# A change to a kernel

A Trainium2 kernel in raw Bass. Each change is traced through the code before it is run; then its result is given, and at the end why.

## The inputs

From the reference program:

~~~python
D_MODEL = 1024
BATCH = 1
SEQ = 512
DEPTH = 1
DEC_BATCH = 8
DEC_SEQ = 4
PAST_LEN = 1024
PAGE_SIZE = 128
D_CONV = D_MODEL // 2
CONV_GROUPS = 8
CONV_W = 3
N_HEADS = 4
HEAD_DK = 64
HEAD_DV = 2 * HEAD_DK
D_ATTN = N_HEADS * HEAD_DV
D_MIX = D_CONV + D_ATTN
D_IN = 3 * D_CONV + 3 * D_ATTN
N_MEM = 256
MEM_HEADS = 4
MEM_DH = D_MODEL // MEM_HEADS
D_FF = 2816
FFN_W = 3
REL_BUCKETS = 32
REL_MAX_EXACT = 16
REL_MAX_DIST = 128
Q_BLOCK = 128
EPS = 1e-6
NEG = -1e30
kernel_name = "hymba_conv_diffattn_decoder_step"
~~~

The reference program's inputs, by name, type and shape:

~~~text
x_prompt: float32 [1, 512, 1024]
x_sample: float32 [8, 4, 1024]
mem_prompt: float32 [1, 256, 1024]
cache_k: float32 [1, 80, 128, 4, 128]
cache_v: float32 [1, 80, 128, 4, 128]
page_table: int32 [8, 8]
state_conv_mix: float32 [1, 8, 2, 512]
state_conv_ffn: float32 [1, 8, 2, 5632]
cache_mem_k: float32 [1, 8, 256, 4, 256]
cache_mem_v: float32 [1, 8, 256, 4, 256]
rel_bias: float32 [32, 4]
norm_mix_w: float32 [1, 1024]
w_in: float32 [1, 1024, 3072]
conv_mix_w: float32 [1, 3, 512]
conv_mix_b: float32 [1, 512]
lambda_q1: float32 [1, 64]
lambda_k1: float32 [1, 64]
lambda_q2: float32 [1, 64]
lambda_k2: float32 [1, 64]
subln_w: float32 [1, 128]
w_out: float32 [1, 1024, 1024]
norm_cross_w: float32 [1, 1024]
norm_mem_w: float32 [1, 1024]
w_cq: float32 [1, 1024, 1024]
w_ckv: float32 [1, 1024, 2048]
w_co: float32 [1, 1024, 1024]
norm_ffn_w: float32 [1, 1024]
w_up: float32 [1, 1024, 5632]
conv_ffn_w: float32 [1, 3, 5632]
conv_ffn_b: float32 [1, 5632]
w_down: float32 [1, 2816, 1024]
norm_final_w: float32 [1024]
~~~

## The kernel

This version passes the check below. Parts that the changes do not touch are left out, as marked.

~~~python
from contextlib import ExitStack
import numpy as np
import concourse.bass as bass
from concourse import mybir
F32 = mybir.dt.float32
F32R = mybir.dt.float32r
I32 = mybir.dt.int32
ALU = mybir.AluOpType
ACT = mybir.ActivationFunctionType
AX = mybir.AxisListType
P = 128
D_MODEL, SEQ, DEC_BATCH, DEC_SEQ, PAST, PAGE = 1024, 512, 8, 4, 1024, 128
D_CONV, HEADS, DK, DV, N_MEM, D_FF, BUCKETS = 512, 4, 64, 128, 256, 2816, 32
MEM_DH = D_MODEL // HEADS
EPS, NEG = 1e-6, -1e30
LAM_INIT = 0.2
KT = D_MODEL // P
CT = D_CONV // P
FT = D_FF // P
HALF_P, HALF_S = SEQ // 2, DEC_BATCH * DEC_SEQ // 2
HALF = HALF_P + HALF_S
TOK = 2 * HALF
BLOCK = [0, P, HALF + HALF_S, HALF + HALF_S + P]
NPAGES = PAST // PAGE
GROUPS, GB = 2, 4
FFN_GROUPS = [range(0, 8), range(8, 15), range(15, 22)]
DIST = 384
W_RING, W_HI_RING = 4, 3
C_PAGE_RING = 8
VEC_ROWS = 5 * KT + 3 * CT + CT + 1
V_MIX, V_CROSS, V_MEM, V_FFN, V_FINAL = 0, KT, 2 * KT, 3 * KT, 4 * KT
V_CW, V_CB, V_SUB = 5 * KT, 5 * KT + 3 * CT, 5 * KT + 4 * CT
def bucket_onehot():
    import math
    m = np.zeros((BUCKETS + 1, DIST), np.float32)
    for col in range(DIST):
        n = col - (P - 1)
        if n < 0:
            m[BUCKETS, col] = 1.0
            continue
        big = 16 + int(np.float32(np.log(np.float32(max(n, 1) / 16.0))) / np.float32(math.log(8.0)) * 16) if n >= 16 else n
        m[min(big, BUCKETS - 1), col] = 1.0
    return m
def row_columns():
    m = np.zeros((P, 5), np.float32)
    for r in range(P):
        if r % 32 < 16:
            m[r, (r % 32) // DEC_SEQ] = 1.0
        else:
            m[r, 4] = 1.0
    return m
OUT_AND_KEYS = [("out", n) for n in range(5)]
OUT_AND_KEYS += [("mem", 0), ("out", 5), ("mem", 1), ("out", 6), ("mem", 2), ("out", 7)]
OUT_AND_KEYS += [("mem", n) for n in range(3, KT)]
FFN_ORDER = []
# ... lines 56 to 65 left out
    tiles = []
    def add(phase, kind, i, weight, row0, rows, col):
        tiles.append(dict(phase=phase, kind=kind, i=i, weight=weight, row0=row0, kt=rows // P,
                          col=col, first=all(w["phase"] != phase for w in tiles), n=len(tiles)))
# ... lines 70 to 76 left out
        for j, kind in ((1, "gc"), (2, "u"), (0, "gb")):
# ... lines 78 to 86 left out
    for phase, kind, i in FFN_ORDER:
# ... lines 88 to 93 left out
TILES = make_tiles()
TILE = {(t["phase"], t["kind"], t["i"]): t["n"] for t in TILES}
FIRST_BY_HALF, AFTER_IN = TILE["in", "gb", 0], TILE["out", "add", 0]
BY_HALF = range(FIRST_BY_HALF, AFTER_IN)
VALUES = range(TILE["mem", "value", 0], TILE["mem", "value", KT - 1] + 1)
def make_schedule():
    s = []
    def tile(phase, kind, i):
        s.append(("tile", TILE[phase, kind, i]))
    first, second, third = (TILE["in", "q", h] for h in range(3))
    def block(k, *steps):
        s.extend([("apply", "in", k), *steps, ("part", first, k)])
# ... lines 106 to 121 left out
    s += [("near",), ("q_blocks",), ("new_bias",)]
    def keys(g, kq):
        return [("k_score", g, kq, h) for h in range(HEADS)]
    beside = [keys(0, kq) for kq in range(4)]
    beside[3] += [("s_soft", 0), ("s_scale", 0)]
    beside.append([("s_turn", 0)])
    beside += [[("v_out", h - 1), ("s_pv", 0, h - 1)] for h in range(1, HEADS + 1)]
    beside.append([("s_new", 0), ("s_norm", 0), ("conv", 0, 0), ("conv", 0, 1)] + keys(1, 0) + [("conv", 0, 2)])
    tiles = [("in", kind, h) for kind in ("k", "v") for h in range(HEADS)] + [("in", "gc", 0), ("in", "u", 0)]
    for f, steps in zip(tiles, beside, strict=True):
        tile(*f)
        s.extend(steps)
    units = [(i, h) for i in range(SEQ // P) for h in range(HEADS)]
    behind_scores = {t: [t] for t in range(len(units) + 1)}
    behind_scores[2] = [("mix_lo", 0), 2]
    behind_scores[3] = [("s_scale", 1), 3]
    behind_scores[8] = [("mix_lo", 1), 8]
    behind_scores[14] = [("mix_lo", 2), 14]
    at_end = {0: keys(1, 1), 1: [("mix", 0)] + keys(1, 2), 2: keys(1, 3) + [("s_soft", 1)], 3: [("s_turn", 1)],
              4: [("s_pv", 1, 0)], 5: [("s_pv", 1, 1), ("conv", 1, 0), ("conv", 1, 1)], 6: [("s_pv", 1, 2), ("conv", 1, 2)],
              7: [("s_pv", 1, 3), ("s_new", 1), ("mix", 1)], 8: [("p_out", 0), ("s_norm", 1)], 9: [("s_out", 0)],
              10: [("s_out", 1)], 11: [("conv", 2, 0), ("conv", 2, 1)], 12: [("conv", 2, 2), ("p_out", 1)],
              13: [("mix", 2)], 16: [("p_out", 2)]}
    def beside_unit(steps):
        for step in steps:
            if isinstance(step, tuple):
                s.append(step)
                continue
            n, half = FIRST_BY_HALF + step // 2, step % 2
            if half == 0:
                s.append(("split", n + 2))
            s.append(("unit", n, half))
            if half:
                s.append(("tile", n))
    for u in range(len(units) + 2):
        if 0 <= u - 1 < len(units):
            s.append(("p_mix", *units[u - 1]))
        if u < len(units):
            s.append(("p_score", *units[u]))
        if 3 <= u < len(units) + 3 and units[u - 3][1] == HEADS - 1:
            s.append(("p_scale", units[u - 3][0]))
        beside_unit(behind_scores.get(u, []))
        if 0 <= u - 1 < len(units):
            s.append(("p_turn", *units[u - 1]))
        if 0 <= u - 2 < len(units):
            s.append(("p_pv", *units[u - 2]))
            if units[u - 2][1] == HEADS - 1:
                s += [("p_norm", units[u - 2][0]), ("p_eps", units[u - 2][0])]
        beside_unit(at_end.get(u, []))
    last = 2 * len(BY_HALF)
    beside_unit([last - 3, ("p_scale", 3), ("conv", 3, 0), ("conv", 3, 1), last - 2, ("conv", 3, 2), ("p_out", 3),
                 last - 1, ("mix", 3), ("mix_lo", 3)])
    s += [("part", n, k) for n in (AFTER_IN, AFTER_IN + 1) for k in range(CT - 1)]
    s += [("squares", k, "mem") for k in range(KT)]
    for phase, n in OUT_AND_KEYS:
        tile(phase, "add" if phase == "out" else "mem", n)
        if phase == "out":
            s.append(("squares", n - 1, "x") if n else ("norm", "mem"))
# ... lines 180 to 193 left out
    units = [(hp, i) for hp in range(2) for i in range(4)]
# ... lines 195 to 221 left out
    for phase, kind, n in FFN_ORDER:
        if (phase, n) == ("down2", 0):
            s += [("half_tile", TILE[phase, kind, 0]), ("half_tile", TILE[phase, kind, 1])]
# ... lines 225 to 238 left out
SCHEDULE = make_schedule()
HALVED = {step[1] for step in SCHEDULE if step[0] == "half_tile"}
PARTS = {n: sum(step[:2] == ("part", n) for step in SCHEDULE) for n in range(len(TILES))}
FILLS = {
# ... lines 243 to 250 left out
Y_PARTS = [(0, 4), (4, 7), (7, KT)]
def number_fills():
    count = dict(S0=0, S1=0, Y0=0, SB=0, T0=0, T1=0)
    out, held = [], {}
    def use(slot):
        count[slot] += 1
        return slot, count[slot] - 1
    for step in SCHEDULE:
        kind = step[0]
        uses = [use(slot) for slot in FILLS.get(kind, [])]
# ... lines 261 to 271 left out
            count["S1"] -= 1
            uses = uses[:1]
        if kind == "s_pv":
            if step[2] == 0:
                held["s", step[1]] = use("SB" if step[1] else "S1")
            uses = [held["s", step[1]]]
        if kind in ("s_new", "s_norm"):
            uses = [held["s", step[1]]]
        if kind == "p_pv":
            if step[2] == 0:
                held["p", step[1]] = use("T1")
            uses = [held["p", step[1]]]
        if kind in ("p_norm", "p_scale"):
# ... lines 285 to 302 left out
NUMBERED = number_fills()
PAGE_GROUPS = [(step[1], "k" if step[0] == "k_score" else "v", step[2]) for step in SCHEDULE
               if (step[0] == "k_score" and step[3] == 0) or step[0] == "s_pv"]
PAGE_AREA = [0, 1, 2, 0, 1, 2, 0, 1] + [0, 1] * 4
PAGE_TURN = [PAGE_AREA[:j].count(area) for j, area in enumerate(PAGE_AREA)]
PAGE_LATER = [next((k for k in range(j + 1, len(PAGE_AREA)) if PAGE_AREA[k] == area), None)
              for j, area in enumerate(PAGE_AREA)]
def page_place(n):
    return PAGE_AREA[n // (2 * GB)], n % (2 * GB), PAGE_TURN[n // (2 * GB)]
def self_page(g, cache, kq, b, pg):
    first = PAGE_GROUPS.index((g, cache, kq)) * 2 * GB
    return first + (pg * GB + b if cache == "v" else 2 * b + pg)
def cross_page(g, cache, kt, b):
    return ((g * 2 + (cache == "v")) * 2 + kt) * GB + b
def build(nc, t):
    ctx = ExitStack()
    with ctx:
        sems = {}
        def sem(name):
            if name not in sems:
                sems[name] = ctx.enter_context(nc.semaphore(name))
            return sems[name]
        def sb(name, shape, dtype=F32, stack=ctx, side=None):
            return stack.enter_context(nc.sbuf_tensor(name, shape, dtype, side=side))
# ... lines 327 to 344 left out
        def lend(area, start, shape):
            n = int(np.prod(shape))
            v = area[:, start:start + n]
            if len(shape) == 1:
                return v
            names = " ".join(f"d{i}" for i in range(len(shape)))
            return v.rearrange(f"p ({names}) -> p {names}", **{f"d{i}": m for i, m in enumerate(shape)})
# ... lines 352 to 358 left out
        b_hi = sb("b_hi", [P, KT, TOK], F32R, right, "right")
# ... lines 360 to 378 left out
        row_cols = sb("row_cols", [P, 5], F32, one)
        lam_row = sb("lam_row", [P, 1], F32, one)
        small = sb("small", [P, 72], F32, one)
# ... lines 382 to 402 left out
        o_sbs = [o_sb, lend(more_pages, 3584, (HEADS * DV,))]
# ... lines 404 to 423 left out
        conv = sb("conv", [P, 2, TOK], F32, three)
        three.close()
        proj = [ctx.enter_context(nc.psum_tensor(f"proj{i}", [P, 2, 512], F32)) for i in range(2)]
        score = ctx.enter_context(nc.psum_tensor("score", [P, 2, 512], F32))
        bank = {"S0": score[:, 0, :], "S1": score[:, 1, :], "Y0": proj[1][:, 0, :], "SB": proj[1][:, 1, :]}
        THIRD = TILE["in", "q", 2]
        def tile_banks(n):
            return score if n == THIRD else proj[n % 2]
        unit_bank = [proj[0][:, 0, 0:HALF], proj[0][:, 1, 0:HALF], proj[1][:, 0, 0:HALF]]
        for name in ("T0", "T1"):
            bank[name] = ctx.enter_context(nc.psum_tensor(name, [P, 512], F32))[:, :]
# ... lines 435 to 441 left out
        free = {s: sem(f"free_{s}") for s in ("S0", "S1", "Y0", "SB", "T0", "T1")}
        ready = {ph: sem(f"ready_{ph}") for ph in ("in", "mem", "cq", "up", "final")}
        def page(n):
            area, at, _ = page_place(n)
            if area > 0:
                return (pages, more_pages)[area - 1][:, at * HEADS * DV:(at + 1) * HEADS * DV]
            rows = early_pages[at // GB][:, CT:KT, :].rearrange("p a b -> p (a b)")
            return rows[:, at % GB * HEADS * DV:(at % GB + 1) * HEADS * DV]
        def wait_page(eng, n):
            area, at, turn = page_place(n)
            eng.wait_ge(sem(f"page_loaded{area}_{at}"), 16 * (turn + 1))
        def wait_full(eng, use):
            eng.wait_ge(full[use[0]], use[1] + 1)
        def wait_empty(eng, use):
            if use[1] > 0:
                eng.wait_ge(free[use[0]], use[1])
        def wait_taken(eng, slot, n):
            eng.wait_ge(free[slot], n + 1)
        def wait_tile_out(eng, n):
            if n in VALUES:
                eng.wait_ge(sem("mv_out"), 2 * ((n - VALUES.start) // 4 + 1))
            elif n in BY_HALF:
                eng.wait_ge(half_out, 2 * (n - FIRST_BY_HALF) + 2)
            else:
                gone = sum(len(tiles) for tiles in (BY_HALF, VALUES) if n >= tiles.stop)
                eng.wait_ge(tile_out[n % 2], (n - gone) // 2 + 1)
        def free_dims(ap, start, dims):
            return bass.AP(ap.tensor, ap.offset + start, [list(ap.ap[0])] + [list(d) for d in dims])
        def prompt(ap):
            return free_dims(ap, 0, [(HALF + HALF_S, 2), (1, HALF_P)])
        def samples(ap):
            return ap[:, HALF_P:HALF + HALF_S].rearrange("p (a b q) -> p a b q", a=2, q=DEC_SEQ)
        def prompt_of(banks):
            return free_dims(banks, 0, [(512 + HALF_S, 2), (1, HALF_P)])
        def samples_of(banks):
            return free_dims(banks, HALF_P, [(512 - HALF_P, 2), (DEC_SEQ, GB), (1, DEC_SEQ)])
        def sums_of(u, heads=None):
            area = small[:, 56:64] if u // HEADS % 2 == 0 else small[:, 64:72]
            h = u % HEADS
            return area[:, h:h + 5:4] if heads is None else area[:, 0:heads]
        def halves(ap):
            return ap.rearrange("p (a b) -> p a b", a=2)
        def by_half(ap):
            return ap.rearrange("p (a b) -> p a b", a=2)
        def seqs(ap, lo, hi):
            return ap[:, :, lo:hi].rearrange("p (a b) q -> p a b q", a=2)
        def block_cols(ap, k, i):
            if i < 4:
                return ap[:, k, BLOCK[i]:BLOCK[i] + P]
            return ap[:, k, HALF_P:HALF + HALF_S]
        def head_rows(name, j_step, j0, n):
            return free_dims(bank[name], j0, [(j_step, n), (32, GB), (1, DEC_SEQ)])
        split = {"in": (a_hi, a_lo), "out": (b_hi, b_lo), "mem": (a_hi, a_lo), "cq": (c_hi, c_lo),
                 "co": (a_hi, a_lo), "up": (d_hi, d_lo)}
        for g in range(3):
            split[f"down{g}"] = (a_hi, a_lo)
        IN_LAST, OUT_LAST = TILE["in", "gb", CT - 1], TILE["out", "add", KT - 1]
        MEM_FIRST, CQ_LAST, CO_FIRST = TILE["mem", "mem", 0], TILE["cq", "cq", KT - 1], TILE["co", "add", 0]
        norms = [s[1] for s in SCHEDULE if s[0] == "norm"] + ["final"]
        norm_w = {"in": V_MIX, "mem": V_MEM, "cq": V_CROSS, "up": V_FFN, "final": V_FINAL}
        LATE_NORMS = ["mem"]
        use_of = {step: uses for step, uses, _ in NUMBERED}
        latest_at = {step: latest for step, _, latest in NUMBERED}
        attn_parts = {s: n for n, s in enumerate(s for s in SCHEDULE if s[0] in ("s_out", "p_out"))}
        LAST = len(TILES) - 1
# ... lines 507 to 525 left out
            def load_rest_of_first():
                sp.dma_start(w_raw[:, 0, 2:KT, :], t["w_in"][TILES[0]["col"] // P, :, 2:KT, :]).then_inc(w_loaded[0], 16)
# ... lines 528 to 734 left out
        def _(pe):
# ... lines 736 to 749 left out
            def tile(n, latest, k0, k1):
                w = TILES[n]
                hi, lo = split[w["phase"]]
                if n == 0 and k1 <= 2:
                    pe.wait_ge(sem("w_first_lo"), 1)
                else:
                    pe.wait_ge(w_lo_ready, n + 1)
                if n in (AFTER_IN, AFTER_IN + 1):
                    wait_tile_out(pe, AFTER_IN - 1)
                    wait_taken(pe, "SB", latest["SB"])
                elif n == CO_FIRST + 1:
                    wait_taken(pe, "Y0", latest["Y0"])
                    wait_taken(pe, "SB", latest["SB"])
                elif n >= 2 and n != THIRD:
                    wait_tile_out(pe, n - 2)
                width = HALF if w["phase"] != "mem" else N_MEM
                halves = 2 if w["phase"] != "mem" else 1
                for k in range(k0, k1):
                    if w["first"]:
                        if w["phase"] in ready:
                            pe.wait_ge(ready[w["phase"]], k + 1)
                        elif w["phase"] == "out" and k < CT:
                            pe.wait_ge(sem("mixer_ready"), k + 1)
                        elif w["phase"] == "out" and k == CT:
                            wait_taken(pe, "T0", latest["T0"])
                        elif w["phase"] == "co":
                            if k == 0:
                                wait_taken(pe, *use_of["cs_out", GROUPS - 1][2])
                                wait_taken(pe, *use_of["cs_out", GROUPS - 1][3])
                            wait_taken(pe, *use_of["c_pv", k][0])
                        elif w["phase"].startswith("down"):
                            pe.wait_ge(sem("act_ready"), FFN_GROUPS[int(w["phase"][4:])][k] + 1)
                    w_h, w_l = w_hi[:, n % W_HI_RING, k, :], w_lo[:, n % W_RING, k, :]
                    for a, (wt, act) in enumerate(((w_h, hi), (w_h, lo), (w_l, hi))):
                        for half in range(halves):
                            mm = pe.matmul(tile_banks(n)[:, half, 0:width], wt,
                                           act[:, k, half * HALF:half * HALF + width], start=(k == 0 and a == 0),
                                           stop=(k == w["kt"] - 1 and a == 2))
                if k1 == w["kt"]:
                    mm.then_inc(tile_done, 1)
# ... lines 790 to 819 left out
            def turn(use, parts):
                wait_empty(pe, use)
                for src, col in parts:
                    rows = src.shape[0]
                    width = int(np.prod(src.shape[1:]))
                    mm = pe.transpose(bank[use[0]][0:width, col:col + rows], src, ident[0:rows, 0:rows])
                mm.then_inc(full[use[0]], 1)
            for step, uses, latest in NUMBERED:
# ... lines 828 to 853 left out
                    if kind == "half_tile" or begun < kt:
                        tile(arg, latest, *((0, begun) if kind == "half_tile" else (begun, kt)))
# ... lines 856 to 892 left out
                elif kind == "s_pv":
                    g, kq = step[1:]
                    if kq == 0:
                        wait_empty(pe, uses[0])
                        wait_taken(pe, *use_of["s_turn", g][1])
                        wait_taken(pe, *use_of["s_turn", g][2])
                        pe.wait_ge(sem("s_keys_zero"), 1)
                    for pg in range(2):
# ... lines 901 to 909 left out
                    wait_taken(pe, *use)
                    for b in range(GB):
                        mm = pe.matmul(bank[uses[0][0]][32 * b:32 * b + 32, :], s_keys[0:32, 8 * GB + b, :],
                                       v_tok[0:32, 4, :], start=False, stop=True, tile_position=(0, 32 * b))
                    mm.then_inc(full[uses[0][0]], 1)
                elif kind == "s_out":
                    wait_taken(pe, *use_of["s_norm", arg][0])
                    turn(uses[0], [(o_sbs[arg][:, h * P:(h + 1) * P], h * P) for h in range(HEADS)])
                elif kind == "p_score":
                    i, h = step[1:]
                    if h == 0 and i == 0:
                        for hh in range(HEADS):
                            wait_tile_out(pe, TILE["in", "k", hh])
# ... lines 923 to 939 left out
                elif kind == "p_pv":
                    i, h = step[1:]
                    u = i * HEADS + h
                    if h == 0:
                        wait_empty(pe, uses[0])
                    wait_taken(pe, *use_of["p_turn", i, h][0])
                    if u == 0:
                        wait_taken(pe, *use_of["v_out", HEADS - 1][0])
                    for j in range(i + 1):
                        mm = pe.matmul(bank["T1"][:, h * P:(h + 1) * P], p_keys[:, u % 2, j, :],
# ... lines 950 to 952 left out
                elif kind == "p_out":
                    wait_taken(pe, *use_of["p_norm", arg][0])
                    turn(uses[0], [(o_blk[:, h * P:(h + 1) * P], h * P) for h in range(HEADS)])
                elif kind == "c_score":
# ... lines 957 to 973 left out
                elif kind == "c_pv":
                    wait_tile_out(pe, VALUES[-1])
                    wait_taken(pe, *use_of["c_turn", 1, 3][0])
                    wait_empty(pe, uses[0])
                    if arg % 3:
# ... lines 979 to 1035 left out
        def _(act):
            chain = [0]
            squares = [0]
            def done(ins):
                chain[0] += 1
                ins.then_inc(sem("act_step"), 1)
                act.wait_ge(sem("act_step"), chain[0])
            def split_hi(n):
                if n >= len(TILES):
                    return
                kt = TILES[n]["kt"]
                act.wait_ge(w_loaded[n % W_RING], 16 * (n // W_RING + 1))
                if n >= W_HI_RING:
                    act.wait_ge(tile_done, n - W_HI_RING + 1)
                act.activation(w_hi[:, n % W_HI_RING, 0:kt, :], w_raw[:, n % W_RING, 0:kt, :],
                               ACT.Copy).then_inc(w_hi_ready, 1)
            def rstd_of(out, in_, width_scale):
                done(act.activation(out, in_, ACT.Ln, bias=eps[0:out.shape[0], 0:1], scale=width_scale))
                return act.activation(out, out, ACT.Exp, scale=-0.5)
            act.dma_start(page_ids[:, :], t["page_table"].rearrange("(o b) n -> o (b n)", o=1)).then_inc(sem("ids_loaded"), 16)
            act.preload_act_table_set("natural_log_exp_and_others")
            for step, uses, latest in NUMBERED:
# ... lines 1058 to 1072 left out
                elif kind == "squares":
# ... lines 1074 to 1081 left out
                    elif step[2] == "mem":
                        act.wait_ge(sem("mem_loaded"), 16)
                        act.wait_ge(full["T0"], use_of["s_out", 1][0][1] + 1)
                    else:
                        phase = {"cq": "out", "up": "co", "final": "down2"}[norms[q // KT]]
# ... lines 1087 to 1093 left out
                elif kind == "norm":
# ... lines 1095 to 1097 left out
                    for half, use in enumerate(uses):
                        wait_full(act, use)
                        act.activation(log[:, half * HALF:half * HALF + width], bank[use[0]][:, 0:width], ACT.Ln,
                                       bias=eps[:, 0:1], scale=1.0 / D_MODEL).then_inc(free[use[0]], 1)
                    for half, use in enumerate(uses):
                        wait_taken(act, *use)
# ... lines 1104 to 1106 left out
                elif kind == "apply":
                    k, w = step[2], vec[:, norm_w[arg] + step[2]:norm_w[arg] + step[2] + 1]
                    if arg == "final":
                        act.activation(x[:, k, :], x[:, k, :], ACT.Copy, scale=w).then_inc(ready["final"], 1)
                    elif arg != "mem":
                        if arg == "cq":
# ... lines 1113 to 1129 left out
                            act.activation(hi[:, k, :], normed[:, k % 3, :], ACT.Copy
                                           ).then_inc(sem("normed_hi"), 1)
                elif kind == "bias":
                    wait_full(act, uses[0])
                    act.activation(dist_vec[0:HEADS, :], bank[uses[0][0]][0:HEADS, 0:DIST], ACT.Copy
                                   ).then_inc(free[uses[0][0]], 1)
                elif kind == "split":
                    split_hi(arg)
                elif kind == "conv" and step[2] == 1:
                    act.wait_ge(sem("pre_set"), 3 * (arg + 1))
                    act.wait_ge(sem("pre_zero"), 1)
                    if arg:
                        act.wait_ge(sem("mixer_ready"), arg)
# ... lines 1143 to 1147 left out
                elif kind == "mix":
                    act.wait_ge(sem("mix_done"), arg + 1)
                    act.activation(b_hi[:, arg, :], mixed, ACT.Copy).then_inc(sem("mixed_hi"), 1)
                elif kind == "tile":
                    if arg in BY_HALF:
# ... lines 1153 to 1167 left out
                    if w["kind"] == "mem":
                        if w["i"] == 0:
                            act.wait_ge(sem("k_saved"), 16 * HEADS)
                            act.wait_ge(sem("v_saved"), 32)
                            act.wait_ge(sem("mix_saved"), 16)
                        act.activation(mk_t[:, w["i"], :], out[:, 0, 0:N_MEM], ACT.Copy).then_inc(tile_out[arg % 2], 1)
                elif kind == "v_out":
                    wait_full(act, uses[1])
                    act.activation(v_tok[0:32, 4, arg * P:(arg + 1) * P], bank["T1"][0:32, 0:P], ACT.Copy
                                   ).then_inc(free["T1"], 1)
                elif kind == "s_soft":
                    act.wait_ge(sem("s_max"), arg + 1)
                    act.activation(s_sb, s_sb, ACT.Exp, bias=small[:, 0:1], accum_out=small[:, 1:2]
                                   ).then_inc(sem("s_exp"), 1)
                elif kind == "s_norm":
                    wait_full(act, uses[0])
                    o, src = o_sbs[arg], bank[uses[0][0]]
                    for h in range(HEADS):
                        cols = slice(h * P, (h + 1) * P)
                        ins = act.activation(o[:, cols], src[:, cols], ACT.Square,
                                             scale=row_cols[:, h:h + 1], accum_out=small[:, 4 + h:5 + h])
                        ins.then_inc(sem("s_squares"), 1)
                    act.wait_ge(sem("s_sum"), arg + 1)
                    rstd_of(small[:, 9:10], small[:, 8:9], 1.0 / DV).then_inc(sem("s_rstd"), 1)
                    act.wait_ge(sem("s_row_scale"), arg + 1)
                    for h in range(HEADS):
                        cols = slice(h * P, (h + 1) * P)
                        ins = act.activation(o[:, cols], src[:, cols], ACT.Copy, scale=small[:, 10 + h:11 + h])
                        ins.then_inc(sem("act_side") if h < HEADS - 1 else free[uses[0][0]], 1)
                elif kind in ("s_out", "p_out"):
                    wait_full(act, uses[0])
                    if kind == "s_out":
                        act.activation(b_hi[:, 4:8, HALF_P + HALF_S * arg:HALF + HALF_S * arg].rearrange("p h (b q) -> p h b q", q=DEC_SEQ),
                                       head_rows("T0", P + 4, 0, HEADS), ACT.Copy, scale=sub_w[:, 0:1]
                                       ).then_inc(sem("attn_hi"), 1)
                    else:
                        act.activation(b_hi[:, 4:8, BLOCK[arg]:BLOCK[arg] + P], quads["T0"],
                                       ACT.Copy, scale=sub_w[:, 0:1]).then_inc(sem("attn_hi"), 1)
                elif kind == "p_score":
                    i, h = step[1:]
                    u = i * HEADS + h
                    act.wait_ge(sem("p_max"), u + 1)
                    for c in range(2):
                        act.activation(p_exp[:, u % 2, c, 0:(i + 1) * P], bank[uses[c][0]][:, 0:(i + 1) * P], ACT.Exp,
                                       bias=small[:, 16 + 2 * (u % 2) + c:17 + 2 * (u % 2) + c],
                                       accum_out=sums_of(u)[:, c:c + 1]
                                       ).then_inc(free[uses[c][0]], 1)
                elif kind == "p_turn":
                    i, h = step[1:]
                    u = i * HEADS + h
                    wait_full(act, uses[0])
                    act.activation(p_keys[:, u % 2, 0:i + 1, :], quads["T0"][:, 0:i + 1, :], ACT.Copy
                                   ).then_inc(free["T0"], 1)
                elif kind == "p_norm":
                    wait_full(act, uses[0])
                    if arg:
                        act.wait_ge(full["T0"], use_of["p_out", arg - 1][0][1] + 1)
                    for h in range(HEADS):
                        cols = slice(h * P, (h + 1) * P)
                        ins = act.activation(o_blk[:, cols], bank["T1"][:, cols], ACT.Square,
                                             accum_out=small[:, 28 + h:29 + h])
                        ins.then_inc(sem("o_squared"), 1)
                    act.wait_ge(sem("p_eps"), arg + 1)
                    done(act.activation(small[:, 32:36], small[:, 32:36], ACT.Ln, scale=1.0 / DV))
                    act.activation(small[:, 32:36], small[:, 32:36], ACT.Exp, scale=-0.5).then_inc(sem("p_rstd"), 1)
                elif kind == "c_score":
                    v = 4 * step[1] + step[2]
                    act.wait_ge(sem("c_max"), v + 1)
                    for h2 in range(2):
                        col = 2 * (v % 2) + h2
                        act.activation(c_exp[:, v % 2, h2, :], bank["S1"][:, h2 * N_MEM:(h2 + 1) * N_MEM], ACT.Exp,
                                       bias=c_small[:, col:col + 1], accum_out=c_small[:, 4 + col:5 + col]
                                       ).then_inc(sem("act_side") if h2 == 0 else free["S1"], 1)
                elif kind == "c_pv":
                    wait_full(act, uses[0])
                    act.activation(prompt(a_hi[:, arg, :]), by_half(bank[uses[0][0]]), ACT.Copy).then_inc(sem("cross_hi"), 1)
                elif kind == "cs_soft":
                    act.wait_ge(sem("cs_max"), arg + 1)
                    act.activation(c_s, c_s, ACT.Exp, bias=c_small[:, 16:17], accum_out=c_small[:, 17:18]
                                   ).then_inc(sem("cs_exp"), 1)
                elif kind == "cs_turn":
                    wait_full(act, uses[0])
                    act.activation(cs_keys, bank["T0"][:, 0:N_MEM].rearrange("p (i c) -> p i c", c=P), ACT.Copy
                                   ).then_inc(free["T0"], 1)
                elif kind == "cs_out":
                    wait_full(act, uses[0])
                    ins = act.activation(o_cross[:, 0:512], bank["S0"], ACT.Copy)
                    ins.then_inc(free["S0"], 1)
                    for j in range(2):
                        wait_full(act, uses[2 + j])
# ... lines 1258 to 1262 left out
                elif kind == "ffn":
                    g, i, j = step[1:]
                    if j:
                        act.wait_ge(sem("conv_ffn_done"), 2 * i + 1)
                        act.activation(conv[:, 0, :], conv[:, 0, :], ACT.Silu).then_inc(sem("silu_done"), 1)
                    if i and j == 0:
                        act.wait_ge(sem("act_ready"), i)
# ... lines 1270 to 1276 left out
                    act.activation(prompt(conv[:, j, :]), by_half(up_pad[:, j, i % 2, 0:SEQ]), ACT.Identity,
                                   bias=bias, scale=w0).then_inc(sem("first_tap"), 1)
                    act.activation(samples(conv[:, j, :]), seqs(up_pad_s[:, j, i % 2, :, :], 0, 4), ACT.Identity,
                                   bias=bias, scale=w0).then_inc(sem("first_tap"), 1)
                elif kind == "last_half" and step[2]:
                    cols = slice(arg * HALF, (arg + 1) * HALF)
                    act.wait_ge(sem("last_out"), arg + 1)
                    if arg == 0:
                        act.wait_ge(sem("sums_added"), KT * norms.index("final") + KT - 2)
                    act.activation(square[:, 1, cols], x[:, KT - 1, cols], ACT.Square).then_inc(sem("last_squared"), 1)
                elif kind == "final":
                    cols = slice(arg * HALF, (arg + 1) * HALF)
                    wait_full(act, uses[0])
                    act.activation(rstd[:, cols], bank[uses[0][0]][:, 0:HALF], ACT.Ln, bias=eps[:, 0:1],
                                   scale=1.0 / D_MODEL).then_inc(free[uses[0][0]], 1)
                    wait_taken(act, *uses[0])
                    act.activation(rstd[:, cols], rstd[:, cols], ACT.Exp, scale=-0.5).then_inc(sem("rstd_ready"), 1)
        @block.vector
        def _(dve):
            chain = [0]
            squares = [0]
            def done(ins):
                chain[0] += 1
                ins.then_inc(sem("dve_step"), 1)
                dve.wait_ge(sem("dve_step"), chain[0])
            def side(ins):
                chain[0] += 1
                ins.then_inc(sem("dve_step"), 1)
            def settle():
                dve.wait_ge(sem("dve_step"), chain[0])
            def split_lo(n):
                if n >= len(TILES):
                    return
                kt = TILES[n]["kt"]
                dve.wait_ge(w_hi_ready, n + 1)
                dve.tensor_tensor(w_lo[:, n % W_RING, 0:kt, :], w_raw[:, n % W_RING, 0:kt, :],
                                  w_hi[:, n % W_HI_RING, 0:kt, :].bitcast(F32), ALU.subtract).then_inc(w_lo_ready, 1)
            def conv3(pads, outs, cols):
                w = cols[0:3]
                (pp, ps), (op, os) = pads, outs
                side(dve.scalar_tensor_tensor(out=op, in0=by_half(pp[:, 1:1 + SEQ]), scalar=w[1], in1=op,
                                              op0=ALU.mult, op1=ALU.add))
                done(dve.scalar_tensor_tensor(out=os, in0=seqs(ps, 1, 5), scalar=w[1], in1=os,
                                              op0=ALU.mult, op1=ALU.add))
                side(dve.scalar_tensor_tensor(out=op, in0=by_half(pp[:, 2:2 + SEQ]), scalar=w[2], in1=op,
                                              op0=ALU.mult, op1=ALU.add))
                return dve.scalar_tensor_tensor(out=os, in0=seqs(ps, 2, 6), scalar=w[2], in1=os,
                                                op0=ALU.mult, op1=ALU.add)
            for step, uses, latest in NUMBERED:
# ... lines 1326 to 1378 left out
                    def low(k):
                        dve.wait_ge(sem("normed_hi"), KT * m + k + 1)
                        hi, lo = split[arg]
                        dve.tensor_tensor(lo[:, k, cols], normed[:, k % 3, cols], hi[:, k, cols].bitcast(F32),
                                          ALU.subtract).then_inc(ready[arg], 1)
# ... lines 1384 to 1393 left out
                elif kind == "near":
                    dve.wait_ge(sem("near_loaded"), 16 * 9)
                    far = near_raw[:, :, 2 * P - 1:2 * P]
                    dve.tensor_tensor(near[:, :, :], near_raw[:, :, ::-1], free_dims(far, 0, [(2 * P, HEADS), (0, 2 * P)]),
                                      ALU.subtract).then_inc(sem("near_ready"), 1)
                    dve.tensor_copy(near_s[:, :], near_s_raw[:, ::-1]).then_inc(sem("near_ready"), 1)
                elif kind == "split":
                    split_lo(arg)
                elif kind == "unit":
                    w, half = TILES[arg], step[2]
                    dve.wait_ge(tile_done if half else half_done, arg + 1 if half else arg - FIRST_BY_HALF + 1)
                    cols = slice(half * HALF, (half + 1) * HALF)
                    out = unit_bank[(2 * (arg - FIRST_BY_HALF) + half) % 3]
# ... lines 1407 to 1495 left out
                elif kind == "v_out":
                    wait_full(dve, uses[0])
                    dve.tensor_copy(v_tok[:, 0:4, arg * P:(arg + 1) * P], quads["T0"]).then_inc(free["T0"], 1)
                elif kind == "k_score":
                    g, kq, h = step[1:]
# ... lines 1501 to 1506 left out
                    if kq < 3:
                        dve.tensor_scalar(s_sb[:, kq * 256:kq * 256 + 256], src[:, 0:256], far, None, ALU.add
                                          ).then_inc(taken, 1)
                    else:
                        side(dve.tensor_scalar(s_sb[:, 768:896], src[:, 0:P], far, None, ALU.add))
                        side(dve.tensor_tensor(s_sb[:, 896:1024], src[:, P:2 * P], near_s[:, 0:P], ALU.add))
                        dve.wait_ge(sem("new_bias_ready"), 8)
                        dve.tensor_tensor(s_sb[:, PAST:PAST + 32], src[:, 2 * P:2 * P + 32], new_bias[:, g, :], ALU.add
                                          ).then_inc(taken, 1)
                elif kind == "s_soft":
                    settle()
                    for use in use_of["k_score", arg, 3, HEADS - 1]:
                        wait_taken(dve, *use)
                    dve.tensor_reduce(small[:, 0:1], s_sb, AX.X, ALU.max, negate=True).then_inc(sem("s_max"), 1)
                elif kind == "s_scale":
                    dve.wait_ge(sem("s_exp"), arg + 1)
                    done(dve.reciprocal(small[:, 2:3], small[:, 1:2]))
                    done(dve.tensor_tensor(small[:, 3:4], small[:, 2:3], lam_row[:, :], ALU.mult))
                    dve.tensor_scalar(s_sb, s_sb, small[:, 3:4], None, ALU.mult).then_inc(sem("s_prob"), 1)
                elif kind == "s_turn":
                    for j, use in enumerate(uses[:2]):
# ... lines 1528 to 1531 left out
                        dve.tensor_tensor(s_keys[:, 16 * j:16 * j + 16, 0:16], src[:, :, 16:32],
                                          s_keys[:, 16 * j:16 * j + 16, 0:16], ALU.add).then_inc(free[use[0]], 1)
                    wait_full(dve, uses[2])
                    src = bank["T0"][0:32, 0:P].rearrange("p (a r) -> p a r", r=32)
                    done(dve.tensor_copy(s_keys[0:32, 32:36, 0:16], src[:, :, 0:16]))
                    dve.tensor_tensor(s_keys[0:32, 32:36, 0:16], src[:, :, 16:32], s_keys[0:32, 32:36, 0:16], ALU.add
                                      ).then_inc(free["T0"], 1)
                elif kind == "s_norm":
                    dve.wait_ge(sem("s_squares"), HEADS * (arg + 1))
                    dve.tensor_reduce(small[:, 8:9], small[:, 4:8], AX.X, ALU.add).then_inc(sem("s_sum"), 1)
                    dve.wait_ge(sem("s_rstd"), arg + 1)
                    dve.tensor_scalar(small[:, 10:14], row_cols[:, 0:4], small[:, 9:10], None, ALU.mult
                                      ).then_inc(sem("s_row_scale"), 1)
                elif kind in ("s_out", "p_out"):
                    wait_full(dve, uses[0])
                    dve.wait_ge(sem("attn_hi"), attn_parts[step] + 1)
                    if kind == "s_out":
                        cols = slice(HALF_P + HALF_S * arg, HALF + HALF_S * arg)
                        for h in range(HEADS):
                            dve.scalar_tensor_tensor(
# ... lines 1552 to 1554 left out
                                op0=ALU.mult, op1=ALU.subtract
                            ).then_inc(sem("dve_side") if h < HEADS - 1 else free["T0"], 1)
                        continue
                    cols = slice(BLOCK[arg], BLOCK[arg] + P)
                    dve.scalar_tensor_tensor(out=b_lo[:, CT:KT, cols], in0=quads["T0"], scalar=sub_w[:, 0:1],
                                             in1=b_hi[:, CT:KT, cols].bitcast(F32), op0=ALU.mult,
                                             op1=ALU.subtract).then_inc(free["T0"], 1)
                elif kind == "p_score":
                    i, h = step[1:]
# ... lines 1564 to 1581 left out
                elif kind == "p_scale":
                    dve.wait_ge(sem("p_rstd"), arg + 1)
                    wait_full(dve, uses[0])
                    dve.tensor_tensor(o_blk.rearrange("p (h d) -> p h d", h=HEADS), quads["T1"],
                                      free_dims(small[:, 32:36], 0, [(1, HEADS), (0, DV)]), ALU.mult
                                      ).then_inc(free["T1"], 1)
                elif kind == "p_mix":
                    i, h = step[1:]
# ... lines 1590 to 1604 left out
                                             op0=ALU.mult, op1=ALU.add).then_inc(sem("p_eps"), 1)
# ... lines 1606 to 1694 left out
_OUTS = [("y", (P, KT, TOK)), ("k", (P, HEADS, TOK)), ("v_prompt", (1, 1, SEQ, HEADS, DV)),
         ("v_sample", (1, DEC_BATCH, DEC_SEQ, HEADS, DV)), ("conv_mix", (P, CT, 18)), ("conv_ffn", (P, 2 * FT, 18)),
         ("mem_k", (P, KT, N_MEM)), ("mem_v", (1, 1, N_MEM, HEADS, MEM_DH))]
def rows(a):
    return np.ascontiguousarray(a.transpose(2, 1, 0)).reshape(a.shape[2], -1)
def returned(got):
    def both(name):
        a = rows(got[name])
        prompt = np.concatenate([a[:HALF_P], a[HALF_P + 2 * HALF_S:]])
        return prompt, np.ascontiguousarray(a[HALF_P:HALF_P + 2 * HALF_S])
    (yp, ys), (kp, ks) = both("y"), both("k")
    mix, ffn = rows(got["conv_mix"]), rows(got["conv_ffn"])
    return (yp.reshape(1, SEQ, D_MODEL), ys.reshape(DEC_BATCH, DEC_SEQ, D_MODEL), kp.reshape(1, 1, SEQ, HEADS, 2 * DK),
            got["v_prompt"], ks.reshape(1, DEC_BATCH, DEC_SEQ, HEADS, 2 * DK), got["v_sample"],
            mix[:2].reshape(1, 1, 2, D_CONV), mix[2:].reshape(1, DEC_BATCH, 2, D_CONV),
            ffn[:2].reshape(1, 1, 2, 2 * D_FF), ffn[2:].reshape(1, DEC_BATCH, 2, 2 * D_FF),
            rows(got["mem_k"]).reshape(1, 1, N_MEM, HEADS, MEM_DH), got["mem_v"])
def columns(*rows):
    return np.concatenate([np.reshape(r, (-1, P)) for r in rows]).T
# ... lines 1714 to 1735 left out
def kernel(**inputs):
# ... lines 1737 to 1744 left out
    for name, a in given.items():
        arrays[f"in_{name}"] = a
        t[name] = nc.dram_tensor(f"in_{name}", a.shape, mybir.dt.from_np(a.dtype), kind="ExternalInput").ap()
    for name, shape in _OUTS:
        t[f"out_{name}"] = nc.dram_tensor(f"out_{name}", shape, F32, kind="ExternalOutput").ap()
    t["scratch_bias"] = nc.dram_tensor("scratch_bias", (HEADS, DIST), F32, kind="Internal").ap()
# ... lines 1751 to 1754 left out
~~~

## The check

Each version is built for the chip and then run in the instruction-level simulator with its race detector on. The run must end, and the outputs must be finite and agree with the reference within bounds. A version can fail by a data race, a semaphore race, a deadlock, NaN or inf, wrong values, a read of memory that it has not written, or a refusal by the build. The simulator fills memory that was never written with NaN and refuses most reads of bytes that still belong to an earlier tile.

## Change 1, to the kernel above

~~~diff
--- before.py
+++ after.py
@@ -126,51 +126,67 @@
     beside[3] += [("s_soft", 0), ("s_scale", 0)]
     beside.append([("s_turn", 0)])
     beside += [[("v_out", h - 1), ("s_pv", 0, h - 1)] for h in range(1, HEADS + 1)]
-    beside.append([("s_new", 0), ("s_norm", 0), ("conv", 0, 0), ("conv", 0, 1)] + keys(1, 0) + [("conv", 0, 2)])
-    tiles = [("in", kind, h) for kind in ("k", "v") for h in range(HEADS)] + [("in", "gc", 0), ("in", "u", 0)]
+    tiles = [("in", kind, h) for kind in ("k", "v") for h in range(HEADS)] + [("in", "gc", 0)]
     for f, steps in zip(tiles, beside, strict=True):
         tile(*f)
         s.extend(steps)
+    s += [("half_tile", TILE["in", "u", 0]), *keys(1, 0), ("s_new", 0), ("s_norm", 0)]
+    tile("in", "u", 0)
+    s += [("conv", 0, 0), ("conv", 0, 1)]
     units = [(i, h) for i in range(SEQ // P) for h in range(HEADS)]
     behind_scores = {t: [t] for t in range(len(units) + 1)}
-    behind_scores[2] = [("mix_lo", 0), 2]
-    behind_scores[3] = [("s_scale", 1), 3]
-    behind_scores[8] = [("mix_lo", 1), 8]
-    behind_scores[14] = [("mix_lo", 2), 14]
-    at_end = {0: keys(1, 1), 1: [("mix", 0)] + keys(1, 2), 2: keys(1, 3) + [("s_soft", 1)], 3: [("s_turn", 1)],
-              4: [("s_pv", 1, 0)], 5: [("s_pv", 1, 1), ("conv", 1, 0), ("conv", 1, 1)], 6: [("s_pv", 1, 2), ("conv", 1, 2)],
-              7: [("s_pv", 1, 3), ("s_new", 1), ("mix", 1)], 8: [("p_out", 0), ("s_norm", 1)], 9: [("s_out", 0)],
-              10: [("s_out", 1)], 11: [("conv", 2, 0), ("conv", 2, 1)], 12: [("conv", 2, 2), ("p_out", 1)],
-              13: [("mix", 2)], 16: [("p_out", 2)]}
+    for t, step in ((1, ("conv", 0, 2)), (2, ("mix", 0)), (3, ("mix_lo", 0)), (4, ("s_scale", 1)), (6, ("conv", 1, 2)),
+                    (7, ("s_out", 0)), (8, ("mix", 1)), (8, ("p_out", 0)), (9, ("mix_lo", 1)), (11, ("s_out", 1)),
+                    (12, ("conv", 2, 2)), (12, ("p_out", 1)), (14, ("mix", 2)), (15, ("mix_lo", 2)), (15, ("p_out", 2))):
+        behind_scores[t].insert(0, step)
+    at_end = {1: [("s_rows", 0)] + keys(1, 1), 2: keys(1, 2), 3: keys(1, 3) + [("s_soft", 1)], 4: [("s_turn", 1)],
+              5: [("s_pv", 1, 0), ("conv", 1, 0), ("conv", 1, 1)], 6: [("s_pv", 1, 1)], 7: [("s_pv", 1, 2)],
+              8: [("s_pv", 1, 3), ("s_new", 1), ("s_norm", 1)], 9: [("s_rows", 1)],
+              11: [("conv", 2, 0), ("conv", 2, 1)]}
+    sample_root, block_root = {1: 0, 9: 1}, {4 * i + 6: i for i in range(3)}
+    parts_due = []
     def beside_unit(steps):
         for step in steps:
             if isinstance(step, tuple):
                 s.append(step)
                 continue
             n, half = FIRST_BY_HALF + step // 2, step % 2
-            if half == 0:
-                s.append(("split", n + 2))
+            if half:
+                s.append(("split_lo", n + 2))
+            else:
+                parts_due.append(n + 2)
             s.append(("unit", n, half))
             if half:
                 s.append(("tile", n))
+    def split_due():
+        while parts_due:
+            s.append(("split_hi", parts_due.pop()))
     for u in range(len(units) + 2):
         if 0 <= u - 1 < len(units):
             s.append(("p_mix", *units[u - 1]))
+        if u in sample_root:
+            s.append(("s_root", sample_root[u]))
+        if u in block_root:
+            s.append(("p_root", block_root[u]))
         if u < len(units):
             s.append(("p_score", *units[u]))
-        if 3 <= u < len(units) + 3 and units[u - 3][1] == HEADS - 1:
-            s.append(("p_scale", units[u - 3][0]))
+        if u in block_root:
+            s += [("p_eps", block_root[u]), ("p_scale", block_root[u])]
+        if u in sample_root:
+            s.append(("s_sum", sample_root[u]))
         beside_unit(behind_scores.get(u, []))
         if 0 <= u - 1 < len(units):
             s.append(("p_turn", *units[u - 1]))
+        split_due()
         if 0 <= u - 2 < len(units):
             s.append(("p_pv", *units[u - 2]))
             if units[u - 2][1] == HEADS - 1:
-                s += [("p_norm", units[u - 2][0]), ("p_eps", units[u - 2][0])]
+                s.append(("p_norm", units[u - 2][0]))
         beside_unit(at_end.get(u, []))
     last = 2 * len(BY_HALF)
-    beside_unit([last - 3, ("p_scale", 3), ("conv", 3, 0), ("conv", 3, 1), last - 2, ("conv", 3, 2), ("p_out", 3),
-                 last - 1, ("mix", 3), ("mix_lo", 3)])
+    beside_unit([last - 3, ("p_root", 3), ("p_eps", 3), ("p_scale", 3), ("conv", 3, 0), ("conv", 3, 1), last - 2])
+    split_due()
+    beside_unit([("p_out", 3), last - 1, ("conv", 3, 2), ("mix", 3), ("mix_lo", 3)])
     s += [("part", n, k) for n in (AFTER_IN, AFTER_IN + 1) for k in range(CT - 1)]
     s += [("squares", k, "mem") for k in range(KT)]
     for phase, n in OUT_AND_KEYS:
@@ -275,7 +291,7 @@
             if step[2] == 0:
                 held["s", step[1]] = use("SB" if step[1] else "S1")
             uses = [held["s", step[1]]]
-        if kind in ("s_new", "s_norm"):
+        if kind in ("s_new", "s_norm", "s_rows"):
             uses = [held["s", step[1]]]
         if kind == "p_pv":
             if step[2] == 0:
@@ -913,7 +929,10 @@
                                        v_tok[0:32, 4, :], start=False, stop=True, tile_position=(0, 32 * b))
                     mm.then_inc(full[uses[0][0]], 1)
                 elif kind == "s_out":
-                    wait_taken(pe, *use_of["s_norm", arg][0])
+                    if arg == 0:
+                        pe.wait_ge(sem("s_rows_ready"), 1)
+                    else:
+                        wait_taken(pe, *use_of["s_rows", arg][0])
                     turn(uses[0], [(o_sbs[arg][:, h * P:(h + 1) * P], h * P) for h in range(HEADS)])
                 elif kind == "p_score":
                     i, h = step[1:]
@@ -1133,7 +1152,7 @@
                     wait_full(act, uses[0])
                     act.activation(dist_vec[0:HEADS, :], bank[uses[0][0]][0:HEADS, 0:DIST], ACT.Copy
                                    ).then_inc(free[uses[0][0]], 1)
-                elif kind == "split":
+                elif kind == "split_hi":
                     split_hi(arg)
                 elif kind == "conv" and step[2] == 1:
                     act.wait_ge(sem("pre_set"), 3 * (arg + 1))
@@ -1181,19 +1200,27 @@
                                    ).then_inc(sem("s_exp"), 1)
                 elif kind == "s_norm":
                     wait_full(act, uses[0])
-                    o, src = o_sbs[arg], bank[uses[0][0]]
+                    src, out = bank[uses[0][0]], o_sbs[1]
+                    if arg == 0:
+                        act.activation(o_sbs[0], src, ACT.Copy).then_inc(free[uses[0][0]], 1)
+                        wait_taken(act, *uses[0])
+                        src = o_sbs[0]
                     for h in range(HEADS):
                         cols = slice(h * P, (h + 1) * P)
-                        ins = act.activation(o[:, cols], src[:, cols], ACT.Square,
-                                             scale=row_cols[:, h:h + 1], accum_out=small[:, 4 + h:5 + h])
-                        ins.then_inc(sem("s_squares"), 1)
+                        act.activation(out[:, cols], src[:, cols], ACT.Square, scale=row_cols[:, h:h + 1],
+                                       accum_out=small[:, 4 + h:5 + h]).then_inc(sem("s_squares"), 1)
+                elif kind == "s_root":
                     act.wait_ge(sem("s_sum"), arg + 1)
                     rstd_of(small[:, 9:10], small[:, 8:9], 1.0 / DV).then_inc(sem("s_rstd"), 1)
+                elif kind == "s_rows":
+                    act.wait_ge(sem("s_squares"), HEADS * (arg + 1))
                     act.wait_ge(sem("s_row_scale"), arg + 1)
+                    o, src = o_sbs[arg], bank[uses[0][0]] if arg else o_sbs[0]
                     for h in range(HEADS):
                         cols = slice(h * P, (h + 1) * P)
                         ins = act.activation(o[:, cols], src[:, cols], ACT.Copy, scale=small[:, 10 + h:11 + h])
-                        ins.then_inc(sem("act_side") if h < HEADS - 1 else free[uses[0][0]], 1)
+                        taken = free[uses[0][0]] if arg else sem("s_rows_ready")
+                        ins.then_inc(sem("act_side") if h < HEADS - 1 else taken, 1)
                 elif kind in ("s_out", "p_out"):
                     wait_full(act, uses[0])
                     if kind == "s_out":
@@ -1227,6 +1254,7 @@
                         ins = act.activation(o_blk[:, cols], bank["T1"][:, cols], ACT.Square,
                                              accum_out=small[:, 28 + h:29 + h])
                         ins.then_inc(sem("o_squared"), 1)
+                elif kind == "p_root":
                     act.wait_ge(sem("p_eps"), arg + 1)
                     done(act.activation(small[:, 32:36], small[:, 32:36], ACT.Ln, scale=1.0 / DV))
                     act.activation(small[:, 32:36], small[:, 32:36], ACT.Exp, scale=-0.5).then_inc(sem("p_rstd"), 1)
@@ -1397,7 +1425,7 @@
                     dve.tensor_tensor(near[:, :, :], near_raw[:, :, ::-1], free_dims(far, 0, [(2 * P, HEADS), (0, 2 * P)]),
                                       ALU.subtract).then_inc(sem("near_ready"), 1)
                     dve.tensor_copy(near_s[:, :], near_s_raw[:, ::-1]).then_inc(sem("near_ready"), 1)
-                elif kind == "split":
+                elif kind == "split_lo":
                     split_lo(arg)
                 elif kind == "unit":
                     w, half = TILES[arg], step[2]
@@ -1536,7 +1564,7 @@
                     done(dve.tensor_copy(s_keys[0:32, 32:36, 0:16], src[:, :, 0:16]))
                     dve.tensor_tensor(s_keys[0:32, 32:36, 0:16], src[:, :, 16:32], s_keys[0:32, 32:36, 0:16], ALU.add
                                       ).then_inc(free["T0"], 1)
-                elif kind == "s_norm":
+                elif kind == "s_sum":
                     dve.wait_ge(sem("s_squares"), HEADS * (arg + 1))
                     dve.tensor_reduce(small[:, 8:9], small[:, 4:8], AX.X, ALU.add).then_inc(sem("s_sum"), 1)
                     dve.wait_ge(sem("s_rstd"), arg + 1)
~~~

### Trace

1. The diff, hunk by hunk.
- `make_schedule`: `("in","u",0)` leaves the paired list. `half_tile`, `keys(1,0)`, `s_new 0`, `s_norm 0`, the tile and two conv steps follow it. Bank S1, proj and the page areas are touched.
- `behind_scores` and `at_end`: the `mix`, `s_scale`, `s_pv 1`, `s_out`, `p_out` and conv steps move, with T0, SB, `b_hi` and `b_lo` behind them.
- `split` becomes `split_hi` and `split_lo`. `s_root`, `s_rows`, `s_sum` and `p_root` are new kinds.
- `number_fills`: `s_rows` gets the held bank.
- PE `s_out` waits on `s_rows_ready`, or on the free count for arg 1.
- ACT `s_norm` copies S1 to `o_sbs[0]`, and its squares go to `o_sbs[1]`. `s_root`, `s_rows` and `p_root` are separate branches.
- DVE: `split_lo` and `s_sum` are renamed branches.

2. Tile numbers. q, k and v take 0 to 11, gc0 is 12, u0 is 13 and gb0 is 14. `last - 3` follows unit 16, so `last` is 20 and BY_HALF is 14..23, which makes AFTER_IN 24. Tile 13 is in proj[1], which holds Y0 and SB. Does `keys(1,0)`, now between its halves, write SB? The bank of `k_score` is in the left-out part of FILLS and `number_fills`, so this stays undecided. The same part decides whether it takes S1, which `s_pv 0` still holds.

3. The splits. Even step t=0 queues 16, and ACT emits `split_hi 16`. Step 1 emits `split_lo 16` on DVE, which waits `w_hi_ready` >= 17. Step 16 (n=22) queues 24, and step 17 emits lo 24. Step 18 queues 25, `split_due` drains it, and step 19 emits lo 25. `split_hi(16)` waits `tile_done` >= 14, that is tile 13, which is issued before the units. Tile 16 is first needed at step 4. There is no cycle here.

4. `s_norm 0`. ACT copies S1 to `o_sbs[0]` and increments free, and `wait_taken` covers the copy before the squares read it. The squares write `o_sbs[1]`, which is `more_pages` columns 3584 to 4095. That is area 2, place 7. Who reads that place last? PAGE_AREA gives area 2 to groups 2 and 5, and group 5 is `s_pv(0,1)`. ACT waits for the full count that `s_new 0` posts, after that matmul. The place is free.

5. `s_rows 0` scales `o_sbs[0]` in place. It waits `s_squares` >= 4, so the squares have read it, and `s_row_scale` >= 1. The last of four ACT writes posts `s_rows_ready`, and ACT is a strict FIFO. For arg 1 the squares and the scaled rows both write `o_sbs[1]`, with `s_squares` >= 8 between them. `small[:,4:8]` is rewritten by `s_norm 1` only after `s_root 0` saw `s_sum` >= 1. These waits hold.

6. The cross waits at u=1. ACT is at `s_root 0`, waiting for `s_sum`. DVE must first finish its `p_score(0,1)`, whose S banks were freed by ACT `p_score(0,0)`. DVE then reduces, ACT posts `s_rstd`, and DVE scales. At u=6 the chain is the same: ACT `p_root 0` waits for `p_eps`, which DVE reaches after `p_score(1,2)`, and `p_scale 0` then frees T1 before `p_pv(1,0)`. At the end, `p_root 3`, `p_eps 3`, `p_scale 3` follow in order. No cycle is formed by the printed lines.

7. The mixer. `mix 0` at u=2 comes after units 0 and 1 (gb0). `conv(1,1)` at the end of u=5 waits `mixer_ready` >= 1, and `mix_lo 0` is at u=3. `mix 1` at u=8 comes after steps 6 and 7 (tile 17, gb1). `mix 2` at u=14 comes after 12 and 13. `mix_lo` now follows one gc unit. Whether that unit touches `mixed` is in the left-out unit lines.

8. `p_out 0` at u=8 precedes `p_norm 1` at u=9, which waits for its full T0. `p_out 1` at u=12 precedes `p_norm 2` at u=13, and `p_out 2` at 15 precedes 17. `o_blk` is safe.

9. Page areas against the moved `s_out` and `s_pv`. The groups in schedule order are k(0,0..3) = 0..3, v(0,0..3) = 4..7, k(1,0..3) = 8..11 and v(1,0..3) = 12..15. The tail `[0, 1] * 4` gives area 0 to groups 8, 10, 12 and 14. Group 14 is `s_pv(1,2)`. Area 0 is `early_pages[at // GB][:, CT:KT, :]`: two tensors, rows 4 to 7, with the first 2048 of 4*544 columns used. Which tensors? The assignment is not printed. Rows 0 to 3 being excluded, while `mix` fills `b_hi[:, arg, :]` for arg 0 to 3 in the same period, points to `b_hi` and `b_lo`. `a_hi`/`a_lo` still feed the "in" tiles over all eight rows.

10. Under that reading, who writes rows 4 to 7? ACT `s_out` writes `b_hi[:, 4:8, HALF_P + HALF_S * arg:...]`, DVE writes the matching `b_lo`, and `p_out` writes whole blocks. Before the change `s_pv(1,2)` stood at the end of u=6, `p_out 0` at u=8 and `s_out 0` at u=9, so the last area-0 read preceded every such write. After the change `s_out 0` is in `behind_scores[7]`, while `(7, [("s_pv", 1, 2)])` is in `at_end`, later in the same u. `p_out 0` at u=8 is still behind it, so only `s_out 0` has crossed.

11. Do the bytes overlap? For `s_out 0` the columns are 256 to 271 of each row, so flat h*544 + 256 onward: 256, 800, 1344, 1888. All lie below 2048, inside the pages at places 0 to 3 (and 4 to 7 in the second tensor).

12. Does a wait separate them? The loads of group 14 follow the release of group 12, `s_pv(1,0)` at u=5. They are in flight, or landed, by u=7. ACT `s_out 0` waits only `wait_full(act, uses[0])`, and PE's transpose waits only `s_rows_ready` and T0. None of them names `page_loaded0_*`. So the DMA write of those pages and the ACT and DVE writes of `b_hi`/`b_lo` are unordered, and `s_pv(1,2)` then reads pages holding attention columns. The left-out load code can wait for its own area's readers, but nothing printed makes ACT wait for it.

13. The other moved output, `s_out 1` at u=11, comes after `s_pv(1,3)` at u=8, and the `p_out` steps after u=8 are likewise clear. SB is released by `s_rows 1` before tile AFTER_IN+1, by the latest count.

14. Weighing. The new `s_norm` split and the root steps hold. The weak place is `s_out 0` at u=7 ahead of the last area-0 page group. It rests on `early_pages` being the `b` pair, which the row range strongly suggests. Overlapping DMA and ACT writes would be reported as a race before any value is compared. The undecided banks of `keys(1,0)` add a smaller risk. The forecast is a data race.

Verdict before the run: it fails with a data race (chance of passing: 27 in 100).

### Result

The version failed with a data race.

~~~text
RaceCondition: Single-core race (core 0)
WRITE(b_hi) without proper synchronization with prior op WRITE(early_pages0) that updates page_loaded0_0 to 112, but this WRITE only waited on page_loaded0_0 >= 96. The prior op is SDMA packets on HWDGE queue of SP (qSPDynamicHW) engines 0,1,2,3,4,5,6,7,8,9,10,11,12,13,14,15 (#140 on engine 0).
Prior Instruction I-1831 :  SP DMACopy out=[dt.float32@early_pages0_set+2176:[[4352, 128], [1, 512]], R64[SP_bcreg0_lo:SP_bcreg0_hi]] in=[dt.float32@in_cache_v_set:R[SP_tmp_1829][[512, 128], [1, 512]], R64[SP_bcreg0_lo:SP_bcreg0_hi]] queue=qSPDynamicHW mode=Copy oob_is_err=True cce_op=AluOpType.bypass single_packet=False ant_dge_precooked=True  update:S[page_loaded0_0]+=16
Current Instruction I-10121 : ACT Activation wait:S[full_T0]>=17 out=[dt.float32r@b_hi_set+2432:[[4352, 128], [544, 4], [1, 16]]] in=[dt.float32@T0_set:[[512, 128], [132, 4], [32, 4], [1, 4]], 0, dt.float32@sub_w_set:[[1, 128], [1, 1]], 0] func=ActivationFunctionType.Copy  update:S[attn_hi]++1
~~~

## Why change 1 failed

Another version passed the same check. Against the failing version:

~~~diff
--- before.py
+++ after.py
@@ -136,7 +136,7 @@
     units = [(i, h) for i in range(SEQ // P) for h in range(HEADS)]
     behind_scores = {t: [t] for t in range(len(units) + 1)}
     for t, step in ((1, ("conv", 0, 2)), (2, ("mix", 0)), (3, ("mix_lo", 0)), (4, ("s_scale", 1)), (6, ("conv", 1, 2)),
-                    (7, ("s_out", 0)), (8, ("mix", 1)), (8, ("p_out", 0)), (9, ("mix_lo", 1)), (11, ("s_out", 1)),
+                    (8, ("mix", 1)), (8, ("p_out", 0)), (9, ("mix_lo", 1)), (10, ("s_out", 0)), (11, ("s_out", 1)),
                     (12, ("conv", 2, 2)), (12, ("p_out", 1)), (14, ("mix", 2)), (15, ("mix_lo", 2)), (15, ("p_out", 2))):
         behind_scores[t].insert(0, step)
     at_end = {1: [("s_rows", 0)] + keys(1, 1), 2: keys(1, 2), 3: keys(1, 3) + [("s_soft", 1)], 4: [("s_turn", 1)],
~~~

The message's ACT write is `s_out 0`: offset 2432 = 4*544 + 256, `b_hi` rows 4:8, 16 columns. It meets a 512-column cache_v load at offset 2176 = 4*544. So `early_pages0` lies over `b_hi`, though that allocation is not printed.

`PAGE_AREA` gives area 0 to groups 0, 3, 6, 8, 10, 12, 14. The count 112 = 16*7 is therefore turn 6, group 14, `s_pv(1,2)`, and 96 is group 12, `s_pv(1,0)`. The change puts `(7, ("s_out", 0))` in `behind_scores`, ahead of `7: [("s_pv", 1, 2)]` in `at_end`. ACT waits only for the T0 transpose, and when PE issued it PE had waited for 96, not 112.

The repair, `(10, ("s_out", 0))`, puts that transpose behind PE's page waits and matmuls of `s_pv(1,2)`, so `full_T0` carries the order to ACT. That cures the fault. In the first kernel `9: [("s_out", 0)]` against `s_pv(1,2)` at 6 did the same.

The deciding rule comes from the code and message: shared bytes need the last page's load and read to be ordered before the write. A chip would be harmed: the Trainium skill's DMA page says data has landed only at the full semaphore count, so the load could overwrite attention columns, or the matmul could read them as page values.

The trace in hindsight. The forecast was right. Steps 9 to 12 decided it, and the message bears out their numbers: group 14, a V page, released after group 12, and row offset 256. 

Step 9 rested on a guess, that `early_pages` is the `b_hi` and `b_lo` pair. The message confirms `b_hi` for `early_pages0`. For `b_lo` it is only likely, since DVE's write was not reported.

Step 12 left the load's own waits open. The message shows that none ordered this ACT write.

Steps 2 and 7 left doubts on unprinted lines: the bank of `keys(1,0)`, and `mixed` beside a gc unit. The passing version keeps both orders, so its simulator pass settles them for the check.

To carry over. When a schedule change moves a write earlier into memory that still serves as a page area, find the last page group of that area by its turn count, and check that the write's wait chain includes that group's load and its last read.
